# A change to a kernel

A Trainium2 kernel in raw Bass. Each change is traced through the code before it is run; then its result is given, and at the end why.

## The inputs

From the reference program:

~~~python
D_MODEL = 1024
BATCH = 1
SEQ = 256
DEPTH = 1
N_META = 16
BLOCK_Q = 128
EPS = 1e-6
MLA_HEADS = 8
MLA_Q_RANK = 256
MLA_KV_RANK = 256
MLA_NOPE_DIM = 64
MLA_ROPE_DIM = 32
MLA_V_DIM = 64
MLA_QK_DIM = MLA_NOPE_DIM + MLA_ROPE_DIM
ROPE_THETA = 10000.0
DIFF_HEADS = 4
DIFF_HEAD_DIM = 64
DIFF_V_DIM = 2 * DIFF_HEAD_DIM
DIFF_QK_WIDTH = DIFF_HEADS * 2 * DIFF_HEAD_DIM
DIFF_V_WIDTH = DIFF_HEADS * DIFF_V_DIM
NUM_BUCKETS = 32
MAX_DISTANCE = 128
_S1 = MLA_Q_RANK
_S2 = _S1 + MLA_KV_RANK
_S3 = _S2 + MLA_ROPE_DIM
_S4 = _S3 + DIFF_QK_WIDTH
_S5 = _S4 + DIFF_QK_WIDTH
IN_WIDTH = _S5 + DIFF_V_WIDTH
IN_SPLITS = (_S1, _S2, _S3, _S4, _S5)
MIX_WIDTH = MLA_HEADS * MLA_V_DIM + DIFF_V_WIDTH
PEER_HEADS = 8
PEER_N_KEYS = 128
PEER_N_EXPERTS = PEER_N_KEYS * PEER_N_KEYS
PEER_TOPK = 16
PEER_QUERY_DIM = 256
PEER_SUBKEY_DIM = PEER_QUERY_DIM // 2
PEER_CHUNK = 128
MEM_LEN = 256
HEAD_DIM = 64
CONV_CH = D_MODEL // 4
MOBA_WIDTH = D_MODEL // 2
GLA_WIDTH = D_MODEL // 4
def setup_inputs(seed=0):
    out = dict(first_inputs(seed))
    for name, value in second_inputs(seed + 1).items():
        if name != "x":
            out[name + "_2"] = value
    return out
def setup_inputs(seed=0):
    import zlib
    import numpy as np
    out = dict(_drawn_inputs(seed))
    spreads = {}
    factors = {'mla_q_norm': 5.27,
     'mla_kv_norm': 4.521,
     'mla_qk_norm_q': 5.222,
     'mla_qk_norm_k': 5.171,
     'sc_conv_b_2': 6.914,
     'gla_b_gate_2': 8.0,
     'gla_norm_g_2': 4.787,
     'norm_xattn_g_2': 8.0,
     'norm_mem_g_2': 8.0,
     'ffn_conv_b_2': 27.752,
     'norm_ffn_g_2': 8.0}
    for name, (base, spread) in spreads.items():
        noise = np.random.default_rng([zlib.crc32(name.encode()), seed]).standard_normal(out[name].shape)
        drawn = base * np.exp(spread * noise) if base else spread * noise
        out[name] = __import__('jax').numpy.asarray(drawn.astype(out[name].dtype))
    for name, factor in factors.items():
        out[name] = (out[name] * factor).astype(out[name].dtype)
    return out
~~~

## The kernel

This version passes the check below. Parts that the changes do not touch are left out, as marked.

~~~python
from contextlib import ExitStack
import math
import numpy as np
import concourse.bass as bass
from concourse import mybir
F32 = mybir.dt.float32
F32R = mybir.dt.float32r
BF16 = mybir.dt.bfloat16
U32 = mybir.dt.uint32
ALU = mybir.AluOpType
ACT = mybir.ActivationFunctionType
AX = mybir.AxisListType
P = 128
D = 1024
KT = D // P
NQ = 256
N_META = 16
# ... lines 18 to 20 left out
RING = 4
LOADS_AHEAD = RING + 2
QK, NOPE, ROPE, HEADS = 96, 64, 32, 8
DH = 4
# ... lines 25 to 27 left out
LINE = FAR + NQ + 1
PH, NKEYS, TOPK = 8, 128, 16
# ... lines 30 to 32 left out
MH, GH, GDK, GDV, CHUNK = 8, 4, 32, 64, 64
# ... lines 34 to 41 left out
B_EARLY = B_QUERY + 4 * PH
B_BESIDE = B_QUERY + 2 * PH + EARLY - EARLY_G
B_V = B_QUERY + 2 * PH + EARLY
# ... lines 45 to 57 stand in the diff
                  ("xattn", 8), ("mem", 8), ("ffn2", 8), ("cw", 6 * FT), ("cb", 2 * FT), ("final", 8)):
    PARAMS[_name] = (sum(n for _, n in PARAMS.values()), _n)
# ... lines 60 to 80 left out
class At:
    def __init__(self, first, i=0, stride=0):
        self.first, self.i, self.stride = first, i, stride
    def plus(self, k):
        return At(self.first + k, self.i, self.stride)
    def mod(self, m):
        assert self.stride % m == 0
        return self.first % m
    def div(self, m):
        assert self.stride % m == 0
        return self.value(self.first // m, self.stride // m)
    def value(self, first=None, stride=None):
        first = self.first if first is None else first
        stride = self.stride if stride is None else stride
        return first + self.i * stride if stride else first
def build(nc, dram):
    ctx = ExitStack()
    with ctx:
# ... lines 99 to 101 left out
        def sem(name):
            if name not in sems:
                sems[name] = ctx.enter_context(nc.semaphore(name))
            return sems[name]
# ... lines 106 to 108 left out
        x_op = sb("x_op", [P, 2, KT * NK], F32R)
# ... lines 110 to 120 left out
        with nc.sbuf_tensor("before_first", [P, 22272], F32):
            with nc.sbuf_tensor("first_op", [P, 2, KT, NQ], F32R) as first_op:
# ... lines 123 to 127 left out
        ps = ctx.enter_context(nc.psum_tensor("ps", [P, 8, 512], F32))
# ... lines 129 to 138 left out
        sq = area(KT * NK)
        xf = area(KT * NK)
# ... lines 141 to 145 left out
        probs_t = area(2, 2 * NQ)
# ... lines 147 to 197 left out
        o_diff = proj.rearrange("p a b -> p (a b)")[:, 0:DH * NQ].rearrange("p (a b) -> p a b", a=DH)
# ... lines 199 to 212 left out
        soft = area(2, PH, TOPK)
# ... lines 214 to 219 left out
        proj2 = area(25, NQ)
        conv_u = area(2, NQ)
        conv_y = area(2, NQ)
# ... lines 223 to 239 left out
        y_gla = area(2, NQ)
# ... lines 241 to 260 left out
        def pcol(name, k=0, rows=P):
            return par[0:rows, PARAMS[name][0] + k:PARAMS[name][0] + k + 1]
        def con(name, rows=P, at=None):
# ... lines 264 to 269 left out
        def x_k(part, k, T):
            return x_op[:, part, k * T:(k + 1) * T]
        def x_all(part, T):
            return x_op[:, part, 0:KT * T]
        def flat2(a):
            return a.rearrange("p a b -> p (a b)")
        def banks(a, n):
            return ps[:, a:a + n, :].rearrange("p a b -> p (a b)")
# ... lines 278 to 286 left out
        M_IN2 = M_PEER
        M_OUT2 = M_IN2 + 25
        M_XQ = M_OUT2 + KT
        M_XO = M_XQ + 2
        M_FFN = M_XO + 2
        R_ATTN, R_MEM, R_PEER, R_MIX, R_XATTN, R_FFN, R_FINAL = range(7)
# ... lines 293 to 314 left out
        U_MLA, U_DIFF, U_MOBA, U_X = (0, HEADS, HEADS + 2 * DH, HEADS + 2 * DH + MH)
# ... lines 316 to 323 left out
        def out_tile(kind, h):
            return h // 2 + dict(mla=0, moba=2, xattn=KT - 2)[kind]
# ... lines 326 to 338 left out
            return sum(NQ - first for _, _, first, _ in key_tiles(u))
        def memory_at(j):
# ... lines 341 to 348 stand in the diff
        BEGUN_BANK = (2, 3, 6)
        def out_bank_of(k):
            return BEGUN_BANK[k] if k < BEGUN_OUT else (M_OUT + k) % 2
        def walk(a, b):
            for i in range(a, b + 2):
                yield (i if i < b else None, i - 1 if a <= i - 1 < b else None, i - 2 if i - 2 >= a else None)
# ... lines 355 to 361 left out
        def _(sp):
# ... lines 363 to 368 left out
                    sp.wait_ge(sem("block_used"), n.first - RING + 1)
# ... lines 370 to 378 left out
                    sp.wait_ge(sem("bank_free"), m.value())
# ... lines 380 to 388 left out
            for n in range(RING, B_EARLY + LOADS_AHEAD):
# ... lines 390 to 399 left out
                if RING + 8 <= n < RING + 8 + DH:
                    h = n - RING - 8
                    sp.wait_ge(sem("line_stored"), 32)
                    for t in range(2):
                        start = FAR - N_META - P * t
                        src = skewed[h, start:start + P * (LINE - 1)].rearrange("(p j) -> p j", j=LINE - 1)[:, 0:NK]
# ... lines 406 to 449 left out
        def _(pool):
# ... lines 451 to 456 left out
            def los(a, b):
                for n in range(a, b):
                    if lo_owner(n) == "pool":
                        lo(At(n))
# ... lines 461 to 476 left out
            def normalise(a, b):
                for u in range(a, b):
                    x = units[u]
                    if x["kind"] == "diff" and x["map"] == 1:
                        continue
                    pool.wait_ge(sem("row_inverse"), u + 1)
                    for t in range(2):
                        s = scores_sb[:, u % 3, t, 0:seen(u, t)]
                        ins = pool.tensor_tensor(s, s, row_inv[:, u % 3, t:t + 1].to_broadcast([P, seen(u, t)]), ALU.mult)
                    ins.then_inc(sem("probs_normed"), 1)
# ... lines 487 to 504 left out
            pool.wait_ge(sem("block_used"), UNDIVIDED_IN)
# ... lines 506 to 530 left out
            def even(first, end):
                first += first % 2
                rounds = (end - first) // RING
                with pool.Fori(0, rounds) as i:
                    for j in range(0, RING, 2):
# ... lines 536 to 543 stand in the diff
            pool.wait_ge(sem("x_odd"), KT // 2 * operands(R_XATTN))
            los(B_XO, B_FFN)
            normalise(U_X, U_END)
            los(B_FFN, B_FFN + 2)
            for b in range(2):
                pool.wait_ge(sem("rms_squares"), KT * R_FFN + 4 * b + 4)
                pool.tensor_tensor(sq[:, 4 * b * NQ:(4 * b + 2) * NQ], sq[:, 4 * b * NQ:(4 * b + 2) * NQ],
                                   sq[:, (4 * b + 2) * NQ:(4 * b + 4) * NQ], ALU.add).then_inc(sem("squares_folded"), 1)
            even(B_FFN + 2, N_BLOCKS)
        @block.scalar
        def _(act):
# ... lines 555 to 558 left out
                    act.wait_ge(sem("block_used"), n.plus(1 - RING).value())
                act.activation(w_hi[:, s, :], raw[:, s, :], ACT.Copy).then_inc(sem("hi_done"), 1)
            ahead = [0]
            def his(upto):
                while ahead[0] < min(upto, N_BLOCKS):
                    if lo_owner(ahead[0]):
                        hi(At(ahead[0]))
                    ahead[0] += 1
            def evacuate(n, m, dst, rows=P, T=NQ, scale=1.0):
                act.wait_ge(sem("block_used"), n + 1)
                act.activation(dst, ps[0:rows, m % 2, 0:T], ACT.Copy, scale=scale).then_inc(sem("bank_free"), 1)
# ... lines 570 to 575 left out
                act.activation(rt[:, 0:T], ps[:, bank, 0:T], ACT.Sqrt, scale=1.0 / D, bias=E_MODEL).then_inc(sem("rms_root"), 1)
            def norm_hi(r, T, n, tiles=range(KT)):
                if n:
                    act.wait_ge(sem("block_used"), n)
# ... lines 580 to 582 left out
            def gained_hi(r, gain, tiles):
                for k in tiles:
                    act.activation(x_k(0, k, NQ), res[:, k, :], ACT.Copy, scale=pcol(gain, k)).then_inc(sem("rms_hi"), 1)
# ... lines 586 to 609 left out
                act.wait_ge(sem("block_used"), B_IN + j + 1)
# ... lines 611 to 623 left out
                ins.then_inc(sem("bank_free"), 1)
            def lat_squares(w):
                src, n = ((proj[:, 0:2, N_META:NK], NQ), (proj[:, 2:4, :], NK))[w]
                act.wait_ge(sem("bank_free"), M_IN + 2 * w + 2)
# ... lines 628 to 646 left out
            act.wait_ge(sem("rms_root"), R_ATTN + 1)
# ... lines 648 to 660 left out
            squares(flat2(mem_t[:, :, :]), 0, NQ, KT)
            evacuate_in(5)
            act.wait_ge(sem("q_product"), 1)
# ... lines 664 to 673 stand in the diff
            evacuate_in(8)
            v_out(2)
# ... lines 676 to 680 left out
            act.activation(rk[0:8, 0, :], ps[0:8, 3, 0:NK], ACT.Sqrt, scale=1.0 / QK, bias=E_MODEL[0:8]).then_inc(sem("k_root"), 1)
# ... lines 682 to 698 left out
                    act.wait_ge(sem("block_used"), B_MEM + j + 1)
# ... lines 700 to 707 left out
            def soft(u):
                act.wait_ge(sem("max_ready"), u + 1)
                kind, h = units[u]["kind"], units[u]["head"]
                for t in range(2):
                    n = seen(u, t)
                    s = scores_sb[:, u % 3, t, 0:n]
                    src = ps[:, 2 + 2 * (u % 2) + t, 0:n] if kind == "xattn" else s
                    ins = act.activation(s, src, ACT.Exp, scale=rq[:, 0, t, h:h + 1] if kind == "mla" else 1.0,
                                         bias=row_max[:, u % 3, t:t + 1], accum_out=row_sum[:, u % 3, t:t + 1])
                ins.then_inc(sem("exp_done"), 1)
            def probs_out(u):
                o = units[u]["out"]
                act.wait_ge(sem("probs_turned"), o + 1)
                n = probs_width(u)
                act.activation(probs_t[:, o % 2, 0:n], ps[:, 6, 0:n], ACT.Copy).then_inc(sem("probs_ready"), 1)
            def head_out(u):
# ... lines 724 to 740 stand in the diff
                        soft(s)
                    if o is not None and units[o]["out"] is not None:
                        head_out(o)
                    if p is not None and units[p]["out"] is not None:
                        probs_out(p)
                    if s == U_MOBA - 1:
                        act.activation(eps[:, 5:6], eps[:, 4:5], ACT.Sqrt)
                    if s in MEMORY_AT:
# ... lines 749 to 756 stand in the diff
            act.wait_ge(sem("sub_sum"), 1)
            act.activation(sub_r, ps[0:8, 0, 0:NQ], ACT.Sqrt, scale=1.0 / (P * (1 - LAMBDA_INIT) ** 2),
                           bias=E_SUB[0:8]).then_inc(sem("sub_root"), 1)
            memory_out(3)
            for h in range(DH):
                act.wait_ge(sem("sub_ready"), h + 1)
                act.activation(x_k(0, 4 + h, NQ), xf[:, h * NQ:(h + 1) * NQ], ACT.Copy).then_inc(sem("sub_hi"), 1)
# ... lines 764 to 766 left out
                act.wait_ge(sem("bank_free"), M_OUT + j + 1)
# ... lines 768 to 778 left out
            act.wait_ge(sem("inverse"), 1)
# ... lines 780 to 790 left out
                act.wait_ge(sem("bank_free"), M_QUERY + 2 * c + 2)
                act.activation(a_out[:, c, :], ge[:, c, :], ACT.Gelu).then_inc(sem("undivided_gelu"), 1)
            def early(c, m):
                act.wait_ge(sem("block_used"), m.plus(B_QUERY - M_QUERY + 1).value())
                if c.first >= RING:
                    act.wait_ge(sem(f"early_stored{c.mod(RING)}"), c.div(RING) * 16)
                act.activation(a_out[:, c.mod(RING), :], ps[:, m.mod(2), 0:NQ], ACT.Gelu).then_inc(sem("bank_free"), 1)
            act.wait_ge(sem("bank_free"), M_QUERY + UNDIVIDED)
# ... lines 799 to 808 left out
                    act.wait_ge(sem("soft_in"), 1)
# ... lines 810 to 827 left out
                act.wait_ge(sem("block_used"), d.value(B_PEER + max(2 * d.first, 1), 2 * d.stride))
# ... lines 829 to 843 left out
            act.wait_ge(sem("block_used"), B_IN2 - 3)
# ... lines 845 to 857 left out
            act.wait_ge(sem("block_used"), B_IN2 - 2)
# ... lines 859 to 877 left out
            for n in range(NCH):
                last = csum[:, CHUNK * n + CHUNK - 1:CHUNK * n + CHUNK]
# ... lines 880 to 884 left out
            act.wait_ge(sem("bank_free"), M_IN2 + 7)
            act.activation(flat2(silu_o), flat2(proj2[:, 22:24, :]), ACT.Silu).then_inc(sem("silu_ready"), 1)
            act.wait_ge(sem("gla_turned"), 1)
            act.activation(flat2(v_gla), banks(2, 2)[0:CHUNK, :], ACT.Copy).then_inc(sem("gla_v"), 1)
            act.activation(flat2(kend_t), ps[0:CHUNK, 4, :], ACT.Copy).then_inc(sem("gla_v"), 1)
            his(B_IN2 + 12)
            act.wait_ge(sem("gla_out"), 1)
            act.activation(sq[:, 0:2 * NQ].rearrange("p (a b) -> p a b", a=2), ps[:, 2:4, 0:NQ], ACT.Square
                           ).then_inc(sem("gla_squares"), 1)
            act.activation(o_gla, ps[:, 2:4, 0:NQ], ACT.Copy).then_inc(sem("gla_o"), 1)
# ... lines 895 to 914 stand in the diff
            attention(U_X, U_END, 1)
            his(B_FFN + 2)
            sqrt_table()
            for b in range(2):
                act.wait_ge(sem("bank_free"), M_XO + b + 1)
# ... lines 920 to 927 left out
                    act.wait_ge(sem("bank_free"), p.value(M_FFN + 2 * p.first + half + 1, 2 * p.stride))
# ... lines 929 to 955 left out
            act.wait_ge(sem("bank_free"), M_FFN + 2 * (FT - 1) + 1)
# ... lines 957 to 973 left out
        def _(dve):
            steps = [0]
            def step(ins):
                steps[0] += 1
                ins.then_inc(sem("dve_step"), 1)
                dve.wait_ge(sem("dve_step"), steps[0])
# ... lines 980 to 985 left out
            def los(upto):
                while ahead[0] < min(upto, N_BLOCKS):
                    if lo_owner(ahead[0]) == "dve":
                        lo(At(ahead[0]))
                    ahead[0] += 1
# ... lines 991 to 1002 left out
            def gained_lo(r, gain, tiles=range(KT)):
                for k in tiles:
                    dve.wait_ge(sem("rms_hi"), KT * (operands(r) - 1) + k + 1)
                    dve.scalar_tensor_tensor(out=x_k(1, k, NQ), in0=res[:, k, :], scalar=pcol(gain, k), in1=x_k(0, k, NQ).bitcast(F32),
                                             op0=ALU.mult, op1=ALU.subtract).then_inc(sem("x_odd" if k % 2 else "x_even"), 1)
            def inverse_root(r, T=NQ):
                dve.wait_ge(sem("rms_root"), r + 1)
# ... lines 1010 to 1053 left out
            dve.wait_ge(sem("rms_root"), R_MEM + 1)
# ... lines 1055 to 1060 left out
            dve.wait_ge(sem("bank_free"), M_IN + 5)
# ... lines 1062 to 1105 left out
            def soft_in(u):
# ... lines 1107 to 1109 left out
                src = [ps[:, b + t, 0:seen(u, t)] for t in range(2)]
# ... lines 1111 to 1125 left out
                if x["kind"] == "diff":
                    if u == U_DIFF:
                        dve.wait_ge(sem("bias_ready"), 1)
                    for t in range(2):
                        ins = dve.scalar_tensor_tensor(out=s[t], in0=src[t], scalar=rq[:, 1, t, 2 * h + x["map"]:2 * h + x["map"] + 1],
                                                       in1=bias[:, h, t, 0:seen(u, t)], op0=ALU.mult, op1=ALU.add)
                elif x["kind"] == "moba":
                    rel = con("rel", at=cst2).rearrange("p (t k) -> p t k", t=2)
                    for t in range(2):
                        ins = dve.scalar_tensor_tensor(out=s[t], in0=rel[:, t, 0:seen(u, t)], scalar=2.0 ** (-8.0 * (h + 1) / MH),
# ... lines 1136 to 1145 left out
            def inverse(u):
                x, r = units[u], row_inv[:, u % 3, :]
                dve.wait_ge(sem("exp_done"), u + 1)
                ins = dve.reciprocal(r, row_sum[:, u % 3, :])
                if x["kind"] == "diff" and x["map"] == 1:
                    step(ins)
                    ins = dve.tensor_scalar(r, r, lam[:, 7:8], None, ALU.mult)
                ins.then_inc(sem("row_inverse"), 1)
            def combine(u):
                dve.wait_ge(sem("row_inverse"), u + 1)
                dve.wait_ge(sem("probs_normed"), u)
                for t in range(2):
                    n = seen(u, t)
                    s = scores_sb[:, u % 3, t, 0:n]
                    ins = dve.scalar_tensor_tensor(out=s, in0=s, scalar=row_inv[:, u % 3, t:t + 1], in1=scores_sb[:, (u - 1) % 3, t, 0:n],
                                                   op0=ALU.mult, op1=ALU.add)
                ins.then_inc(sem("probs_normed"), 1)
            def finish(u):
                x, o = units[u], units[u]["out"]
                if o is None or x["kind"] == "diff":
                    return
# ... lines 1167 to 1179 stand in the diff
                    if s is not None and s >= a + begun:
                        soft_in(s)
                    if before is not None:
                        finish(before)
                    if p is not None and p >= a + inverted:
                        inverse(p)
                        if units[p]["kind"] == "diff" and units[p]["map"] == 1:
                            combine(p)
# ... lines 1188 to 1197 stand in the diff
            soft_in(U_MLA)
            for t in range(3):
# ... lines 1200 to 1212 left out
                                  ).then_inc(sem("y_ready"), 1)
            dve.wait_ge(sem("y_hi"), HEADS + DH)
# ... lines 1215 to 1226 left out
                dve.wait_ge(sem("block_used"), n + 1)
                dve.tensor_tensor(dst, ps[:, bank, 0:NQ], src, ALU.add).then_inc(sem("bank_free"), 1)
# ... lines 1229 to 1236 left out
            def undivided(w):
                dst = q_peer[:, w // 2, :] if w % 2 == 0 else ge[:, w // 2, :]
                dve.wait_ge(sem("block_used"), B_QUERY + w + 1)
                dve.tensor_tensor(dst, ps[:, (M_QUERY + w) % 2, 0:NQ], rb[:, 0:NQ], ALU.mult).then_inc(sem("bank_free"), 1)
# ... lines 1241 to 1244 left out
            dve.wait_ge(sem("rms_root"), R_PEER + 1)
            dve.reciprocal(rb[:, 0:NQ], rt[:, 0:NQ]).then_inc(sem("inverse"), 1)
            dve.wait_ge(sem("inverse"), 1)
# ... lines 1248 to 1289 left out
                              ).then_inc(sem("soft_in"), 1)
# ... lines 1291 to 1348 left out
                    dve.wait_ge(sem("block_used"), c.value(n, c.stride if c.first < EARLY else 2 * c.stride))
# ... lines 1350 to 1367 left out
                dve.wait_ge(sem("bank_free"), M_PEER - RING + 1 + c)
# ... lines 1369 to 1384 left out
            dve.wait_ge(sem("block_used"), B_IN2 - 3)
# ... lines 1386 to 1393 left out
                        dve.wait_ge(sem("block_used"), (B_IN2, N_BLOCKS)[r])
# ... lines 1395 to 1402 left out
            def evacuate_in2(j):
                while at_in2[0] <= j:
                    k = at_in2[0]
                    los(B_IN2 + k + 3)
                    tile = IN2_ORDER[k]
                    dve.wait_ge(sem("block_used"), B_IN2 + k + 1)
                    dve.scalar_tensor_tensor(out=proj2[:, tile, :], in0=ps[:, (M_IN2 + k) % 2, 0:NQ],
                                             scalar=0.125 if 6 <= tile < 10 else 1.0, in1=rb[:, 0:NQ], op0=ALU.mult, op1=ALU.mult
                                             ).then_inc(sem("bank_free"), 1)
                    at_in2[0] += 1
# ... lines 1413 to 1424 left out
            dve.wait_ge(sem("bank_free"), M_IN2 + 3)
# ... lines 1426 to 1437 left out
            for n in range(NCH - 1):
                dve.wait_ge(sem("gla_update"), n + 1)
                step(dve.tensor_tensor(upd[:, n, :], ps[:, 2 + n % 2, 0:256], con("gblk", at=cst2), ALU.mult))
                ins = dve.scalar_tensor_tensor(out=state[:, n + 1, :], in0=state[:, n, :], scalar=decay[:, n:n + 1],
# ... lines 1442 to 1452 left out
            for t in range(2):
                step(dve.reciprocal(acc_sb[:, NQ * t:NQ * (t + 1)], acc_sb[:, NQ * t:NQ * (t + 1)]))
                evacuate_in2(13 + t)
            dve.wait_ge(sem("gla_o"), 1)
            step(dve.scalar_tensor_tensor(out=flat2(y_gla), in0=flat2(o_gla), scalar=pcol("gla"), in1=acc_sb[:, 0:512],
# ... lines 1458 to 1488 stand in the diff
                dve.wait_ge(sem("block_used"), B_XQ + j + 1)
                dve.scalar_tensor_tensor(out=q_x[:, j, :], in0=ps[:, (M_XQ + j) % 2, 0:NQ], scalar=0.125, in1=rb[:, 0:NQ],
                                         op0=ALU.mult, op1=ALU.mult).then_inc(sem("bank_free"), 1)
# ... lines 1492 to 1494 left out
            for b in range(2):
                dve.wait_ge(sem("block_used"), B_XO + b + 1)
                four = flat2(res[:, 4 * b:4 * b + 4, :])
                dve.tensor_tensor(four, banks(2 + 2 * b, 2), four, ALU.add).then_inc(sem("bank_free"), 1)
                los(B_FFN + 1)
                dve.wait_ge(sem("bank_free"), M_XO + b + 1)
# ... lines 1501 to 1505 left out
                dve.wait_ge(sem("block_used"), p.value(done, 3 * p.stride))
                dve.tensor_tensor(up_out[:, half, p.mod(2), :], ps[:, half, 0:NQ], rb[:, 0:NQ], ALU.mult
                                  ).then_inc(sem("bank_free"), 1)
# ... lines 1509 to 1528 left out
                    dve.wait_ge(sem("block_used"), used)
# ... lines 1530 to 1562 left out
            dve.wait_ge(sem("block_used"), N_BLOCKS - 3)
            dve.tensor_tensor(up_out[:, 1, 1, :], ps[:, 0, 0:NQ], rb[:, 0:NQ], ALU.mult).then_inc(sem("bank_free"), 1)
            dve.wait_ge(sem("tap_done"), 2 * (FT - 1) + 1)
            for back, done in ((1, "conv_step"), (2, "conv_done")):
                dve.scalar_tensor_tensor(out=conv_g[:, 1, back:NQ], in0=up_out[:, 1, 1, 0:NQ - back],
                                         scalar=pcol("cw", 6 * (FT - 1) + 5 - back), in1=conv_g[:, 1, back:NQ],
                                         op0=ALU.mult, op1=ALU.add).then_inc(sem(done), 1)
# ... lines 1570 to 1576 left out
        def _(pe):
            def parts(s, wa, wb, k_hi, k_lo):
# ... lines 1579 to 1586 stand in the diff
                for k in tiles:
# ... lines 1588 to 1594 stand in the diff
                return (sem("bank_free"), m - 1) if m >= 2 else None
            def projections(n, m, count, T=NQ, ready=None):
                for j in range(count):
                    project(At(n + j), (m + j) % 2, T, bank_free(m + j), ready if j == 0 else None)
# ... lines 1599 to 1603 left out
            def norm(r, T, bank=2):
                for k in range(KT):
# ... lines 1606 to 1614 stand in the diff
                pe.wait_ge(sem("rms_squares"), KT * (r + 1))
                pe.matmul(ps[:, 2, 0:NQ], ones[:, :], sq[:, (KT - 1) * NQ:KT * NQ], start=False, stop=True
                          ).then_inc(sem("rms_sum"), 1)
# ... lines 1618 to 1648 left out
                mm.then_inc(sem("block_used"), 1)
# ... lines 1650 to 1700 left out
            pe.wait_ge(sem("in_squares"), 5)
            for k in range(2):
# ... lines 1703 to 1711 stand in the diff
            values(2)
            project_in(9)
            pe.wait_ge(sem("q_squares"), 1)
# ... lines 1715 to 1741 left out
            pe.wait_ge(sem("bank_free"), M_IN + 13)
# ... lines 1743 to 1772 left out
                        mm.then_inc(sem("block_used"), 1)
# ... lines 1774 to 1780 left out
            def scores(u):
                x = units[u]
                h, b = x["head"], 2 + 2 * (u % 2)
                if u >= 2:
                    pe.wait_ge(sem("exp_done" if units[u - 2]["kind"] == "xattn" else "scores_read"), u - 1)
                for t in range(2):
                    c, n = slice(P * t, P * t + P), seen(u, t)
                    half = slice(64 * (h % 2), 64 * (h % 2) + 64)
                    if x["kind"] == "mla":
                        q, k = q_full[:, h, c], k_full[:, h, 0:n]
                    elif x["kind"] == "diff":
# ... lines 1792 to 1797 stand in the diff
                    mm = pe.matmul(ps[:, b + t, 0:n], q, k, start=True, stop=True)
                mm.then_inc(sem("scores_done"), 1)
            def outputs_out(o):
                pe.wait_ge(sem("y_hi"), o - 1)
                pe.wait_ge(sem("y_ready"), outputs_read(o))
            def turn(u):
                o = units[u]["out"]
                if o is None:
                    return
                pe.wait_ge(sem("probs_normed"), u + 1)
# ... lines 1808 to 1814 left out
            def weigh(u):
# ... lines 1816 to 1823 left out
                for t, key, first, at in key_tiles(u):
                    if x["kind"] == "mla":
                        v = v_mla[:, t, pair]
                    elif x["kind"] == "diff":
                        v = v_diff[:, t, P * h:P * h + P]
                    elif x["kind"] == "moba":
# ... lines 1830 to 1836 stand in the diff
                pe.wait_ge(sem("sub_squares"), h + 1)
                mm = pe.matmul(ps[0:8, 0, 0:NQ], pair_in[:, 6 - 2 * h:14 - 2 * h], sq[:, h * NQ:(h + 1) * NQ],
# ... lines 1839 to 1841 left out
            def out_begun(j, tiles):
                if j == 2 and tiles[0] == 0:
                    pe.wait_ge(sem("probs_ready"), HEADS + DH)
                project(At(B_OUT + j), out_bank_of(j), NQ, None, None, tiles)
            def attention(a, b, begun, fill=None):
# ... lines 1847 to 1854 stand in the diff
                        out_begun(0, range(3, 4))
                        out_begun(1, range(0, 2))
                    if o is not None:
                        weigh(o)
                        if units[o]["kind"] == "diff" and units[o]["out"] is not None and units[o]["head"]:
                            sub_sum(units[o]["head"] - 1)
                    if b == U_MOBA and p in LAST_MEMORY[1]:
                        memory(3, LAST_MEMORY[1][p])
                    if b == U_MOBA and p == b - 1:
                        pe.wait_ge(sem("scores_read"), b)
                        pe.wait_ge(sem("y_ready"), HEADS)
                        out_begun(0, range(0, 3))
                    if p in ENTRY_WARM:
                        keep_warm(ENTRY_WARM[p], 0)
                    if p is not None:
                        turn(p)
                    if s in MEMORY_AT:
                        memory(MEMORY_AT.index(s))
            scores(U_MLA)
            pe.wait_ge(sem("bank_free"), M_OUT)
# ... lines 1875 to 1895 left out
                        (lambda k: (sem("y_ready"), HEADS // 2 + k + 1)) if j == 0 else None, range(KT // 2, KT))
# ... lines 1897 to 1899 left out
                project(At(B_OUT + j), out_bank_of(j), NQ, (sem("bank_free"), M_OUT + j - 1))
# ... lines 1901 to 1910 left out
                pe.wait_ge(sem("bank_free"), M_QUERY + 2 * j + 1)
# ... lines 1912 to 1924 left out
            last = B_BESIDE - B_EARLY - 1
# ... lines 1926 to 1946 left out
                    project(At(B_BESIDE + j, i, RING), m.mod(2), NQ, (sem("bank_free"), m.plus(-1).value()))
# ... lines 1948 to 1959 left out
                mm.then_inc(sem("block_used"), 1)
# ... lines 1961 to 1968 left out
                mm.then_inc(sem("block_used"), 1)
# ... lines 1970 to 1997 left out
            pe.wait_ge(sem("bank_free"), M_PEER)
# ... lines 1999 to 2009 left out
            def project_in2(j, count=1):
                projections(B_IN2 + j, M_IN2 + j, count, NQ, operand(R_MIX) if j == 0 else None)
# ... lines 2012 to 2063 left out
            spread(4, con("blk64", at=cst2), sq, 2 * NQ).then_inc(sem("gla_sum"), 1)
            project_in2(11)
            pe.wait_ge(sem("bank_free"), M_IN2 + 11)
            for t in range(2):
# ... lines 2068 to 2091 stand in the diff
            pe.wait_ge(sem("kv_back"), 16)
            scores(U_X)
            scores(U_X + 1)
            project(At(B_XQ + 1), (M_XQ + 1) % 2, NQ, None, None, range(KT // 2, KT))
            pe.wait_ge(sem("bank_free"), M_XO)
            def cross_out(b, k, tiles=range(4)):
# ... lines 2098 to 2100 left out
                for f in tiles:
                    a = (2 * f + k) * P
                    for j, (w, x) in enumerate(parts(n.mod(RING), a, a + P, x_k(0, KT - 2 + k, NQ), x_k(1, KT - 2 + k, NQ))):
                        mm = pe.matmul(ps[:, 2 + 2 * b + f // 2, (f % 2) * NQ:(f % 2 + 1) * NQ], w, x,
# ... lines 2105 to 2111 stand in the diff
            cross_out(1, 0)
            pe.wait_ge(sem("y_ready"), HEADS + DH + MH + XH)
# ... lines 2114 to 2116 left out
            def up(p, n):
                for half in range(2):
                    free = (sem("bank_free"), p.value(M_FFN + 2 * p.first - 1 + half, 2 * p.stride)) if p.first else None
# ... lines 2120 to 2287 left out
~~~

## The check

Each version is built for the chip and then run in the instruction-level simulator with its race detector on. The run must end, and the outputs must be finite and agree with the reference within bounds. A version can fail by a data race, a semaphore race, a deadlock, NaN or inf, wrong values, a read of memory that it has not written, or a refusal by the build. The simulator fills memory that was never written with NaN and refuses most reads of bytes that still belong to an earlier tile.

## Change 1, to the kernel above

~~~diff
--- before.py
+++ after.py
@@ -45,13 +45,14 @@
 B_PEER = B_V + EARLY
 B_IN2 = B_PEER + 2 * (NKEYS - EARLY)
 B_OUT2 = B_IN2 + 25
+B_FILL = B_OUT2 - 8
 B_XQ = B_OUT2 + KT
 B_XO = B_XQ + 2
 B_FFN = B_XO + 2
 N_BLOCKS = B_FFN + 3 * FT - 1
 HALF = FF - P * (FT - 1)
 assert HALF == P // 2 and FT % 4 == 2
-IN2_ORDER = [24, 18, 19, 20, 21, 22, 23, 14, 15, 16, 17, 0, 1, 2, 3, 4, 5, 6, 10, 7, 11, 8, 12, 9, 13]
+IN2_ORDER = [24, 18, 19, 20, 21, 22, 23, 14, 15, 16, 17, 6, 10, 7, 11, 2, 8, 12, 3, 9, 13, 4, 5, 0, 1]
 PARAMS = {}
 for _name, _n in (("attn", 8), ("qn", 2), ("kvn", 2), ("qkq", 1), ("qkk", 1), ("tail", 1), ("qkp", 2), ("dq", 1), ("dk", 1), ("lam", 4),
                   ("subln", 1), ("ffn", 8), ("mix", 8), ("scw", 6), ("scb", 2), ("gate_b", 1), ("gla", 1),
@@ -341,8 +342,12 @@
             return ps[:, 0, NQ:2 * NQ] if j == 3 else ps[:, 0, 0:NQ]
         def sub_rows(h):
             return ps[:, 4 + h // 2, (h % 2) * NQ:(h % 2 + 1) * NQ]
-        def out_bank(o):
-            return 7 if o % 2 == 0 else 1
+        def out_at(o, rows=slice(0, P), first=0):
+            if 0 <= o - HEADS - DH < MH:
+                return ps[rows, 7, (o % 2) * NQ + first:(o % 2 + 1) * NQ]
+            return ps[rows, 7 if o % 2 == 0 else 1, first:NQ]
+        def y_k(kind, part, k):
+            return first_op[:, part, k, :] if kind == "moba" else x_k(part, k, NQ)
         def outputs_read(o):
             return min(o - 1, HEADS) if o <= HEADS + DH else o - 1
         BEGUN_OUT = 3
@@ -536,8 +541,10 @@
                         lo(At(first + j, i, RING))
                 los(first + RING * rounds, end)
             even(B_V + 2, B_IN2 + 2)
-            even(B_IN2 + 2, B_OUT2 + 2)
-            normalise(U_MOBA, U_X)
+            even(B_IN2 + 2, B_FILL + 2)
+            for i in range(MH):
+                los(B_FILL + 2 + i, B_FILL + 3 + i)
+                normalise(U_MOBA + i, U_MOBA + i + 1)
             pool_at[0] = B_OUT2 + 2
             add_squares(R_XATTN, B_OUT2)
             los(pool_at[0], B_XO)
@@ -664,10 +671,10 @@
             act.wait_ge(sem("heads_zero"), 1)
             act.activation(flat2(q_mla), banks(4, 4)[0:QK, :], ACT.Copy, scale=pcol("qkq", rows=QK))
             act.activation(flat2(rope_p), banks(4, 4)[QK:P, :], ACT.Copy).then_inc(sem("q_raw"), 1)
-            act.activation(xf[0:QK, 0:HEADS * NQ], banks(4, 4)[0:QK, :], ACT.Square).then_inc(sem("q_squares"), 1)
             act.wait_ge(sem("rms_sum"), R_MEM + 1)
             act.activation(mem_rt, ps[:, 3, 0:NQ], ACT.Sqrt, scale=1.0 / D, bias=E_MODEL).then_inc(sem("rms_root"), 1)
             evacuate_in(6)
+            act.activation(xf[0:QK, 0:HEADS * NQ], banks(4, 4)[0:QK, :], ACT.Square).then_inc(sem("q_squares"), 1)
             evacuate_in(7)
             v_out(0)
             v_out(1)
@@ -724,17 +731,15 @@
                 kind, h, o = units[u]["kind"], units[u]["head"], units[u]["out"]
                 act.wait_ge(sem("out_done"), o + 1)
                 if kind == "diff":
-                    act.activation(sq[:, h * NQ:(h + 1) * NQ], ps[:, out_bank(o), 0:NQ], ACT.Square).then_inc(sem("sub_squares"), 1)
-                    dst, src = o_diff[:, h, :], ps[:, out_bank(o), 0:NQ]
+                    act.activation(sq[:, h * NQ:(h + 1) * NQ], out_at(o), ACT.Square).then_inc(sem("sub_squares"), 1)
+                    dst, src = o_diff[:, h, :], out_at(o)
                 else:
                     rows = slice(64 * (h % 2), 64 * (h % 2) + 64)
-                    dst, src = x_k(0, out_tile(kind, h), NQ)[rows], ps[rows, out_bank(o), 0:NQ]
+                    dst, src = y_k(kind, 0, out_tile(kind, h))[rows], out_at(o, rows)
                 act.activation(dst, src, ACT.Copy).then_inc(sem("y_hi"), 1)
-            def mix_hi():
-                act.wait_ge(sem("block_used"), B_OUT2)
-                act.wait_ge(sem("mix_ready"), 2)
-                act.activation(x_op[:, 0, 0:2 * NQ], flat2(conv_y), ACT.Copy).then_inc(sem("mix_hi"), 1)
-                act.activation(x_op[:, 0, 6 * NQ:8 * NQ], flat2(y_gla), ACT.Copy).then_inc(sem("mix_hi"), 1)
+            def mix_hi(w, src, a):
+                act.wait_ge(sem("mix_ready"), w + 1)
+                act.activation(first_op[:, 0, a:a + 2, :], src, ACT.Copy).then_inc(sem("mix_hi"), 1)
             def attention(a, b, begun=0):
                 for s, p, o in walk(a, b):
                     if s is not None and s >= a + begun:
@@ -749,8 +754,6 @@
                         memory_out(MEMORY_AT.index(s))
                     if s in OUT_HI_AT:
                         his(B_OUT + OUT_HI_AT[s])
-                    if s == U_MOBA + 3:
-                        mix_hi()
                     if s in CROSS_HI_AT:
                         his(B_XO + CROSS_HI_AT[s])
             attention(U_MLA, U_MOBA)
@@ -895,20 +898,28 @@
             his(B_IN2 + 13)
             act.wait_ge(sem("gla_sum"), 1)
             act.activation(acc_sb[:, 0:512], ps[:, 4, :], ACT.Sqrt, scale=1.0 / GDV, bias=E_MODEL).then_inc(sem("gla_root"), 1)
-            his(B_IN2 + 25)
-            his(B_IN2 + 26)
+            his(B_FILL + 2)
             soft(U_MOBA)
             soft(U_MOBA + 1)
-            his(B_IN2 + 27)
-            attention(U_MOBA, U_X, 2)
+            for i, (s, p, o) in enumerate(walk(U_MOBA, U_X)):
+                if s is not None and i >= 2:
+                    soft(s)
+                his(min(B_FILL + 4 + i, B_OUT2 + RING))
+                if i == 3:
+                    mix_hi(0, y_gla, 6)
+                if i == 9:
+                    mix_hi(1, conv_y, 0)
+                if o is not None:
+                    head_out(o)
+                if p is not None:
+                    probs_out(p)
             for j in range(KT):
                 his(B_OUT2 + j + (3 if j < KT - 1 else 4))
                 if j == KT // 2:
                     sqrt_table()
                 act.wait_ge(sem("bank_free"), M_OUT2 + j + 1)
+                gained_hi(R_XATTN, "xattn", (j,))
                 squares(res[:, j, :], j, NQ)
-            act.wait_ge(sem("block_used"), B_XQ)
-            gained_hi(R_XATTN, "xattn", range(KT))
             root(R_XATTN, NQ)
             act.activation(eps[:, 5:6], eps[:, 4:5], ACT.Exp)
             soft(U_X)
@@ -1167,13 +1178,12 @@
                 rows = slice(64 * (x["head"] % 2), 64 * (x["head"] % 2) + 64)
                 k = out_tile(x["kind"], x["head"])
                 dve.wait_ge(sem("y_hi"), o + 1)
-                dve.tensor_tensor(x_k(1, k, NQ)[rows], ps[rows, out_bank(o), 0:NQ], x_k(0, k, NQ)[rows].bitcast(F32),
+                dve.tensor_tensor(y_k(x["kind"], 1, k)[rows], out_at(o, rows), y_k(x["kind"], 0, k)[rows].bitcast(F32),
                                   ALU.subtract).then_inc(sem("y_ready"), 1)
-            def mix_lower():
-                for w, (src, a) in enumerate(((conv_y, 0), (y_gla, 6))):
-                    dve.wait_ge(sem("mix_hi"), w + 1)
-                    dve.tensor_tensor(x_op[:, 1, a * NQ:(a + 2) * NQ], flat2(src), x_op[:, 0, a * NQ:(a + 2) * NQ].bitcast(F32),
-                                      ALU.subtract).then_inc(sem("mix_lo"), 1)
+            def mix_lower(w, src, a):
+                dve.wait_ge(sem("mix_hi"), w + 1)
+                dve.tensor_tensor(first_op[:, 1, a:a + 2, :], src, first_op[:, 0, a:a + 2, :].bitcast(F32),
+                                  ALU.subtract).then_inc(sem("mix_lo"), 1)
             def attention(a, b, begun=0, inverted=0):
                 before = None
                 for s, p, o in walk(a, b):
@@ -1188,10 +1198,6 @@
                     before = o
                     if s == OUT_LO_AT:
                         los(B_OUT + 1)
-                    if s == U_MOBA + 2:
-                        los(B_OUT2 + 2)
-                    if s == U_MOBA + 4:
-                        mix_lower()
                     if s == U_X + 2:
                         los(B_XO + 2)
                 finish(before)
@@ -1458,31 +1464,44 @@
                                           op0=ALU.mult, op1=ALU.mult))
             dve.wait_ge(sem("silu_ready"), 1)
             dve.tensor_tensor(flat2(y_gla), flat2(y_gla), flat2(silu_o), ALU.mult).then_inc(sem("mix_ready"), 1)
-            evacuate_in2(16)
-            dve.wait_ge(sem("bank_free"), M_IN2 + 17)
-            step(dve.tensor_tensor(flat2(conv_u), flat2(proj2[:, 2:4, :]), flat2(proj2[:, 4:6, :]), ALU.mult))
-            for t in range(2):
-                w = [pcol("scw", 3 * t + j) for j in range(3)]
-                step(dve.tensor_scalar(conv_y[:, t, :], conv_u[:, t, :], w[2], pcol("scb", t), ALU.mult, ALU.add))
-                for back in (1, 2):
-                    step(dve.scalar_tensor_tensor(out=conv_y[:, t, back:NQ], in0=conv_u[:, t, 0:NQ - back], scalar=w[2 - back],
-                                                  in1=conv_y[:, t, back:NQ], op0=ALU.mult, op1=ALU.add))
-                evacuate_in2(17 + t)
-            dve.tensor_tensor(flat2(conv_y), flat2(conv_y), flat2(proj2[:, 0:2, :]), ALU.mult).then_inc(sem("mix_ready"), 1)
-            evacuate_in2(21)
             soft_in(U_MOBA)
-            evacuate_in2(22)
+            evacuate_in2(15)
             soft_in(U_MOBA + 1)
             inverse(U_MOBA)
-            evacuate_in2(23)
+            evacuate_in2(16)
             inverse(U_MOBA + 1)
-            evacuate_in2(24)
-            attention(U_MOBA, U_X, 2, 2)
+            for i, (s, p, o) in enumerate(walk(U_MOBA, U_X)):
+                if s is not None and i >= 2:
+                    soft_in(s)
+                if p is not None and i >= 3:
+                    inverse(p)
+                if 1 <= i <= 8:
+                    evacuate_in2(16 + i)
+                if i == 5:
+                    mix_lower(0, y_gla, 6)
+                if i == 6:
+                    dve.wait_ge(sem("bank_free"), M_IN2 + 23)
+                    step(dve.tensor_tensor(flat2(conv_u), flat2(proj2[:, 2:4, :]), flat2(proj2[:, 4:6, :]), ALU.mult))
+                if i in (6, 7):
+                    t = i - 6
+                    w = [pcol("scw", 3 * t + j) for j in range(3)]
+                    step(dve.tensor_scalar(conv_y[:, t, :], conv_u[:, t, :], w[2], pcol("scb", t), ALU.mult, ALU.add))
+                    for back in (1, 2):
+                        step(dve.scalar_tensor_tensor(out=conv_y[:, t, back:NQ], in0=conv_u[:, t, 0:NQ - back], scalar=w[2 - back],
+                                                      in1=conv_y[:, t, back:NQ], op0=ALU.mult, op1=ALU.add))
+                if i == 8:
+                    dve.wait_ge(sem("bank_free"), M_IN2 + 25)
+                    dve.tensor_tensor(flat2(conv_y), flat2(conv_y), flat2(proj2[:, 0:2, :]), ALU.mult).then_inc(sem("mix_ready"), 1)
+                if i >= 3:
+                    finish(U_MOBA + i - 3)
+            mix_lower(1, conv_y, 0)
+            finish(U_X - 1)
             for k in range(KT):
                 los(B_OUT2 + k + 3)
                 add_residual(B_OUT2 + k, (M_OUT2 + k) % 2, res[:, k, :], res[:, k, :])
-            dve.wait_ge(sem("bank_free"), M_XQ)
-            gained_lo(R_XATTN, "xattn")
+                if k:
+                    gained_lo(R_XATTN, "xattn", (k - 1,))
+            gained_lo(R_XATTN, "xattn", (KT - 1,))
             los(B_XQ + 2)
             inverse_root(R_XATTN)
             for j in range(2):
@@ -1579,8 +1598,8 @@
                 return ((w_hi[:, s, wa:wb], k_hi), (w_hi[:, s, wa:wb], k_lo), (w_lo[:, s, wa:wb], k_hi))
             def arrived(n):
                 pe.wait_ge(*rest_taken(n))
-            def project(n, m_bank, T=NQ, free=None, ready=None, tiles=range(KT), last=KT - 1, x=x_k):
-                if 0 in tiles:
+            def project(n, m_bank, T=NQ, free=None, ready=None, tiles=range(KT), last=KT - 1, x=x_k, first=0):
+                if first in tiles:
                     arrived(n)
                     if free is not None:
                         pe.wait_ge(*free)
@@ -1588,7 +1607,7 @@
                     if ready is not None and ready(k) is not None:
                         pe.wait_ge(*ready(k))
                     for j, (w, xp) in enumerate(parts(n.mod(RING), k * P, k * P + P, x(0, k, T), x(1, k, T))):
-                        mm = pe.matmul(ps[:, m_bank, 0:T], w, xp, start=(k == 0 and j == 0), stop=(k == last and j == 2))
+                        mm = pe.matmul(ps[:, m_bank, 0:T], w, xp, start=(k == first and j == 0), stop=(k == last and j == 2))
                 if last in tiles:
                     mm.then_inc(sem("block_used"), 1)
             def bank_free(m):
@@ -1606,9 +1625,6 @@
                     norm_sum(r, k, T, bank)
             def operand(r):
                 return lambda k: (sem("x_odd" if k % 2 else "x_even"), KT // 2 * (operands(r) - 1) + k // 2 + 1)
-            def mixed(n, m, r, begun):
-                projections(n + begun, m + begun, KT - begun)
-                mixed_sum(r)
             def mixed_sum(r):
                 pe.wait_ge(sem("squares_added"), KT - 2 if r == R_PEER else 2 * (KT - 2))
                 pe.matmul(ps[:, 2, 0:NQ], ones[:, :], sq[:, 0:NQ], start=True, stop=False)
@@ -1703,9 +1719,9 @@
                 mm = pe.matmul(ps[:, 3, 0:NQ], ones[:, :], sq[:, k * NQ:(k + 1) * NQ], start=(k == 0), stop=(k == 1))
             mm.then_inc(sem("rms_sum"), 1)
             project_in(6)
-            pe.wait_ge(sem("rms_root"), R_MEM + 1)
             pe.wait_ge(sem("lat_ready"), 2)
             values(0)
+            pe.wait_ge(sem("rms_root"), R_MEM + 1)
             values(1)
             project_in(7)
             project_in(8)
@@ -1792,6 +1808,8 @@
                         half = slice(64 * x["map"], 64 * x["map"] + 64)
                         q, k = dqn[half, h, c], dkn[half, h, 0:n]
                     elif x["kind"] == "moba":
+                        if t == 0 and h % 2 == 0:
+                            pe.wait_ge(sem("bank_free"), M_IN2 + (13, 15, 18, 21)[h // 2])
                         q, k = proj2[half, 6 + h // 2, c], proj2[half, 10 + h // 2, 0:n]
                     else:
                         q, k = q_x[half, h // 2, c], kv_x[half, h // 2, 0:n]
@@ -1830,7 +1848,7 @@
                         v = v_moba[:, t, pair]
                     else:
                         v = kv_x[:, 2 + t, pair]
-                    mm = pe.matmul(ps[:, out_bank(o), first:NQ], v, probs_t[:, o % 2, at:at + NQ - first],
+                    mm = pe.matmul(out_at(o, first=first), v, probs_t[:, o % 2, at:at + NQ - first],
                                    start=(t == 0), stop=(key + P == x["keys"]), skip_group_check=True)
                 mm.then_inc(sem("out_done"), 1)
             def sub_sum(h):
@@ -1847,8 +1865,8 @@
                 for s, p, o in walk(a, b):
                     if s is not None and a + begun <= s + 1 < b:
                         scores(s + 1)
-                    if s is None and fill is not None:
-                        fill(0 if p is not None else 1)
+                    if fill is not None:
+                        fill(s, p)
                     if b == U_MOBA and o in LAST_MEMORY[0]:
                         memory(3, LAST_MEMORY[0][o])
                     if b == U_MOBA and o == b - 1:
@@ -2068,24 +2086,39 @@
                 for f in range(4):
                     mm = pe.transpose(ps[:, 6 + t, f * P:f * P + P], proj2[:, 14 + f, P * t:P * t + P], ident)
                 mm.then_inc(sem("mv_turned"), 1)
-            project_in2(12, 10)
+            project_in2(12, 3)
             pe.wait_ge(sem("gla_o"), 1)
             pe.wait_ge(sem("gla_root"), 1)
-            pe.wait_ge(sem("bank_free"), M_IN2 + 19)
             scores(U_MOBA)
-            project_in2(22)
+            project_in2(15)
             scores(U_MOBA + 1)
-            project_in2(23, 2)
-            pe.wait_ge(sem("bank_free"), M_OUT2)
+            project_in2(16)
             pe.wait_ge(sem("mv_ready"), 2)
-            def first_out2(part):
-                pe.wait_ge(sem("mix_lo"), part + 1)
-                project(At(B_OUT2), M_OUT2 % 2, tiles=(range(0, 2), range(6, 8))[part], last=None)
-            assert M_OUT2 % 2 == 0
-            attention(U_MOBA, U_X, 2, first_out2)
-            pe.wait_ge(sem("y_ready"), HEADS + DH + MH)
-            project(At(B_OUT2), M_OUT2 % 2, tiles=range(2, 6), last=5)
-            mixed(B_OUT2, M_OUT2, R_XATTN, 1)
+            def mixed_k(part, k, T):
+                return first_op[:, part, k, :]
+            def moba_done(heads):
+                pe.wait_ge(sem("y_ready"), HEADS + DH + heads)
+            def first_out2(tiles):
+                project(At(B_OUT2), M_OUT2 % 2, NQ, bank_free(M_OUT2), None, tiles, last=5, x=mixed_k, first=6)
+            def fill_moba(s, p):
+                if s is not None:
+                    project_in2(17 + s - U_MOBA)
+                elif p is not None:
+                    pe.wait_ge(sem("mix_lo"), 1)
+                    first_out2((6, 7))
+                    moba_done(4)
+                    first_out2((2, 3))
+                else:
+                    moba_done(6)
+                    first_out2((4,))
+            attention(U_MOBA, U_X, 2, fill_moba)
+            pe.wait_ge(sem("mix_lo"), 2)
+            first_out2((0, 1))
+            moba_done(MH)
+            first_out2((5,))
+            for j in range(1, KT):
+                project(At(B_OUT2 + j), (M_OUT2 + j) % 2, NQ, bank_free(M_OUT2 + j), x=mixed_k)
+            mixed_sum(R_XATTN)
             projections(B_XQ, M_XQ, 1, NQ, operand(R_XATTN))
             project(At(B_XQ + 1), (M_XQ + 1) % 2, NQ, bank_free(M_XQ + 1), None, range(KT // 2))
             pe.wait_ge(sem("bank_free"), M_XQ + 1)
@@ -2105,7 +2138,10 @@
                                        start=(k == 0 and j == 0 and f % 2 == 0), stop=(k == 1 and j == 2), skip_group_check=True)
                 if k == 1:
                     mm.then_inc(sem("block_used"), 1)
-            def first_heads(part):
+            def first_heads(s, p):
+                if s is not None:
+                    return
+                part = 0 if p is not None else 1
                 pe.wait_ge(sem("y_ready"), HEADS + DH + MH + 2)
                 cross_out(0, 0, range(2 * part, 2 * part + 2))
             attention(U_X, U_END, 2, first_heads)
~~~

### Trace

1. The hunks in order:
 - `B_FILL = B_OUT2 - 8` is new, and `IN2_ORDER` is permuted from index 11.
 - `out_bank` becomes `out_at`: all MOBA outputs go to bank 7, in halves picked by `o % 2`. `y_k` sends MOBA outputs to `first_op`.
 - Pool interleaves `los` with `normalise(U_MOBA + i)`.
 - ACT moves `q_squares` behind `evacuate_in(6)`, splits `mix_hi`, unrolls the MOBA walk, and moves `gained_hi` into the residual loop.
 - DVE unrolls its MOBA walk, with evacuations 17..24, the conv and `mix_lower(0, y_gla, 6)` inside it.
 - PE: `project` gains `first`; `mixed` goes; the `R_MEM` wait moves behind `values(0)`; MOBA `scores` gain `bank_free` waits; `weigh` writes `out_at`; the fills take `(s, p)`; OUT2 reads `first_op`.

2. Does each MOBA score find its q and k tiles? The new order has index 11:6, 12:10, 13:7, 14:11, 15:2, 16:8, 17:12, 18:3, 19:9, 20:13, 21:4, 22:5, 23:0, 24:1. Pair 0 needs index 12 (count 13), pair 1 index 14 (15), pair 2 index 17 (18), pair 3 index 20 (21). The tuple `(13, 15, 18, 21)` matches. Indices 0..10 are unchanged, so the earlier GLA counts still hold.

3. Can the projections and evacuations deadlock? PE trip i runs `project_in2(17 + i)`, i = 0..7, which needs evacuation 15+i. DVE does 15 before the loop and `evacuate_in2(16 + i)` at i = 1..8. So trip 0 needs 15, trip 3 needs 18 (DVE trip 2), and trip 7 needs 22 (DVE trip 6). Scores of head 6 come at PE trip 5 and need evacuation 20, done at DVE trip 4 from PE trip 3's projection. No cycle appears.

4. Weights: ACT trip i reaches `B_FILL+3+i`, which waits for `block_used` `B_FILL+i`, that is projection 16+i at PE trip i-1. Pool's block `B_FILL+2+i` has its hi part at ACT trip i-1, or trip 0 for i = 0. DVE's `los(B_IN2 + k + 3)` at k = 16+i covers through `B_FILL+1+i`, ahead of PE's `B_FILL+i`. Pool's `los` ranges end at `B_OUT2 + 2`, which meets `pool_at[0] = B_OUT2 + 2`. At i = 8 ACT stops at `B_OUT2 + RING`, whose last block waits for `block_used` `B_OUT2`, reached at PE trip 7. This closes.

5. Conv and mix: at DVE trip 6 evacuation 22 has been issued, so the wait for `M_IN2 + 23` can be met; tiles 2..5 are indices 15, 18, 21, 22. At trip 8 evacuation 24 gives 25, covering tiles 0 and 1. `mix_ready` counts `y_gla` first and conv second, and ACT calls `mix_hi(0, y_gla, 6)` then `mix_hi(1, conv_y, 0)`, in the same order. `mix_lower(0)` at DVE trip 5 waits on ACT trip 3; `mix_lower(1)` follows the loop, with ACT's part at trip 9 ahead of `head_out` of head 7. Conv steps are separated by `step`.

6. OUT2's first tile: the calls take tiles (6,7), (2,3), (4), (0,1), (5). With `first=6, last=5`, exactly one start and one stop occur, each k once. `moba_done(4)` at PE trip 8 needs `finish` of head 3 at DVE trip 6. `moba_done(6)` at trip 9 needs head 5, finished at DVE trip 8, whose `head_out` is at ACT trip 7 after PE trip 7. These waits can be met.

7. The residual loop: is dropping ACT's wait for `block_used` `B_XQ` safe? `gained_hi` writes `x_op`, while OUT2 now reads `first_op` through `mixed_k`. The last IN2 reads of `x_op` are behind `bank_free` `M_OUT2 + j + 1`. `gained_lo` for k-1 waits on `rms_hi`, and ACT reaches it after `M_OUT2 + k`. Safe.

8. `first_op` came from a closed `with` block at word offset 22272, so later areas may share its 16 KiB. Those areas are left out, so this stays open. The banks of `values` and `v_out`, which decide the `q_squares` move, are also left out.

9. Now bank 7. `out_at` gives o = 12 columns 0:256, o = 13 columns 256:512, o = 14 columns 0:256 again. `weigh` writes all 128 partitions (`out_at(o, first=first)`); `finish` reads 64 of them, two quadrants of that same bank. Formerly adjacent outputs were in banks 7 and 1. Are the readers of output o-1 done before PE writes output o into the same bank?

10. ACT side: in trip i ACT runs `head_out(o)` and then `probs_out(p)`. So `probs_ready` for output 13 follows ACT's read of output 12 on a FIFO engine. If `weigh` takes its probabilities behind `probs_ready`, ACT's read is ordered.

11. DVE side: `finish(U_MOBA + i - 3)` reads output 12 at DVE trip 3. PE writes output 13 (`weigh(U_MOBA + 1)`) at PE trip 3. The guard printed for output reuse is `outputs_out`: `y_hi >= o - 1` and `y_ready >= outputs_read(o)`. For o = 13, `outputs_read` returns `o - 1` = 12, meaning outputs 0..11 are finished. Output 12's own read makes `y_ready` 13, which is not awaited. The count protects the same half two outputs back, not the bank.

12. Does another chain order it? The probabilities of unit 1 need `inverse(U_MOBA + 1)`, run on DVE before the loop, then Pool's `normalise` and PE's `turn`. PE trip 3 also does `scores(U_MOBA + 4)`, needing `scores_read` of unit 2 (DVE trip 2) and evacuation 17 (DVE trip 1), and `project_in2(20)`, needing evacuation 18 (DVE trip 2). All precede DVE trip 3's `finish`. In that trip DVE first runs `soft_in`, `inverse(U_MOBA + 2)` and evacuation 19, so the read comes late while PE may already be in `weigh`.

13. A middle trip agrees: at trip 6 PE writes output 16 with `y_ready` at 15 and evacuation 21 (DVE trip 5) seen, while DVE reads output 15 at trip 6. By trips 8 and 9 `moba_done(4)` and `moba_done(6)` cover only outputs through 15 and 17, while the neighbours being read are 17 and 18. So every MOBA pair is open.

14. The bytes differ, since the halves are disjoint, and `start` clears only bits of the finished group. So values alone would survive. But the Trainium skill's PSUM page says a TensorE write and a VectorE read of one bank and quadrant at the same time collide even at disjoint columns, and that guarding must be by bank. Nothing printed guards it by bank; part of `weigh` (1816 to 1823) is left out but stands unchanged by the change.

15. Weighing: the projection, weight and mix chains hold as counted. The fault met first is expected to be the unordered access to PSUM bank 7, PE writing output o while DVE's `finish` still reads output o-1, a bank conflict. The unseen aliases of `first_op` are a lesser risk of the same class. The remaining chance of a pass rests on the unseen part of `weigh`, or on a checker that looks only at bytes.

Verdict before the run: it fails with a data race (chance of passing: 40 in 100).

### Result

The version failed with a data race.

~~~text
PsumBankConflict: PSUM bank conflict (core 0): PE WRITE(ps) and the earlier DVE READ(ps) both use PSUM bank 7, partitions 0-31, and nothing orders them: the earlier instruction is DVE instruction #1205 and engine PE is only synchronized with DVE instructions through #1197.
Prior Instruction I-3860 : DVE TensorTensor wait:S[y_hi]>=13 out=[dt.float32r@first_op_set+2560:[[4096, 64], [1, 256]]] in=[dt.float32@ps_set+3584:[[4096, 64], [1, 256]], dt.float32@first_op_set+512:[[4096, 64], [1, 256]]] op=AluOpType.subtract  update:S[y_ready]++1
Current Instruction I-8530 :  PE Matmult wait:S[y_ready]>=12 out=[dt.float32@ps_set+3840:[[4096, 128], [1, 256]]] in=[dt.float32@big_set+9216:[[32768, 128], [1, 256]], dt.float32@big_set+19874:[[32768, 128], [1, 128]]] start_tensor_calc=True stop_tensor_calc=False tile_size=(128, 128) tile_position=(0, 0) 
~~~

## Trying a fix

Step 11 found this. The message's PE matmul writes output 13 at `ps`+3840 behind `y_ready>=12`; the DVE subtract (`y_hi>=13`) reads output 12 at +3584. Both are bank 7. MOBA output o needs a wait for `y_ready` o; returning outputs to bank 1 would meet the interleaved projections.

~~~diff
--- before.py
+++ after.py
@@ -350,4 +350,6 @@
             return first_op[:, part, k, :] if kind == "moba" else x_k(part, k, NQ)
         def outputs_read(o):
+            if HEADS + DH < o < HEADS + DH + MH:
+                return o
             return min(o - 1, HEADS) if o <= HEADS + DH else o - 1
         BEGUN_OUT = 3
~~~

For outputs 13 to 19, PE now waits for the previous `finish`, which itself follows ACT's read. PE trip i needs DVE trip i's `finish`; that needs scores and projections from PE trip i-1 and `head_out` from ACT trip i-1, so no cycle appears. Output 20 is behind `moba_done(MH)`. The main risk is a hidden fault, above all in the left-out areas that may share bytes with `first_op`. Chance of passing: 76 in 100.

The patched version passed the check.

The pass confirms that the stronger `y_ready` wait closes the bank 7 race without a deadlock or another fault in the simulator; the patched version was not run on a chip. It cures the fault. The call of `outputs_out` is in left-out lines, but the message shows its wait, `y_ready>=12`, on the matmul itself. The patch gives up the overlap of PE's write, and of what stands behind it in PE's queue, with DVE's `finish` of the output before. "MOBA output o needs a wait for `y_ready` o" is too wide: output 12 does not, since output 11 is in bank 1.

## Why change 1 failed

The rule, from the Trainium skill's PSUM page, is that two engines need ordering per bank and quadrant; disjoint columns do not help. Before the change, `out_bank` alternated banks 7 and 1, so the previous output in the same bank was output `o - 2`, which the guard covered. By the same page a chip is harmed when the two overlap: `PSUM_COLLISION`, status 1004, and a mostly wrong read. Whether they overlap on a chip was not run.

The trace in hindsight. Step 11 decided it, and step 12's recount holds: the other waits it lists reach only DVE trip 2, before the `finish` of trip 3.

Step 10 rested on the left-out part of `weigh` for the wait on `probs_ready`; the message names only the DVE reader. The patched version leaves the `y_hi` wait as it was, but its `y_ready` wait orders ACT's read too, because `finish` itself waits on `y_hi` for the same output. Step 14 left the same lines open, and the message closes them: no other wait there covers DVE's read.

The `first_op` aliasing and the `q_squares` move, left open in step 8, raise no failure in the patched version, which keeps both.

To carry over. When outputs that alternated between two PSUM banks are packed into column halves of one bank, recount each reuse wait: a guard that covers the output two back must now cover every engine's read of the immediately preceding output in the quadrants that the new one writes.
